# A change to a kernel

A Trainium2 kernel in Tile. Each change is traced through the code before it is run; then its result is given, and at the end why.

## The inputs

From the reference program:

~~~python
D_MODEL = 1024
BATCH = 1
SEQ = 256
DEPTH = 2
D_FF = 2816
NORM_EPS = 1e-6
FFN_RES_WEIGHT = 0.5
GM_WIDTH = 512
GM_GROUPS = 4
GM_CHUNK = 128
RET_HEADS = 4
RET_DK = 64
RET_DV = 128
RET_CHUNK = 128
NSA_HEADS = 8
NSA_KV = 2
NSA_REP = NSA_HEADS // NSA_KV
NSA_DH = 64
CMP_LEN = 32
CMP_STRIDE = 16
CMP_HIDDEN = 128
SLC_BLOCK = 64
N_SELECT = 16
WINDOW = 512
Q_BLOCK = 128
N_NSA_BRANCH = 3
N_MIXERS = 3
MIX_WIDTH = 512
IN_SPLITS = (GM_WIDTH, GM_WIDTH, RET_HEADS * RET_DK, RET_HEADS * RET_DK, RET_HEADS * RET_DV, RET_HEADS * RET_DV, NSA_HEADS * NSA_DH, 6 * NSA_KV * NSA_DH, N_NSA_BRANCH * NSA_HEADS)
D_IN = sum(IN_SPLITS)
BIG = 1e9
NEG = -1e30
kernel_name = 'hybrid_gmlp_retention_nsa_macaron'
_first_inputs = setup_inputs
_narrow_inputs = setup_inputs
~~~

The reference program's inputs, by name, type and shape:

~~~text
x: float32 [1, 256, 1024]
ffn1_norm: float32 [2, 1024]
ffn1_w1: float32 [2, 1024, 5632]
ffn1_w2: float32 [2, 2816, 1024]
mix_norm: float32 [2, 1024]
w_in: float32 [2, 1024, 3864]
gm_ln_g: float32 [2, 512]
gm_ln_b: float32 [2, 512]
gm_ws: float32 [2, 4, 128, 128]
gm_bs: float32 [2, 4, 128]
ret_gn_g: float32 [2, 512]
ret_gn_b: float32 [2, 512]
cmp_pos: float32 [2, 2, 32, 64]
cmp_w1: float32 [2, 2, 2048, 128]
cmp_w2: float32 [2, 2, 128, 64]
w_branch_out: float32 [2, 3, 512, 1024]
w_merge_gate: float32 [2, 1024, 3072]
b_merge_gate: float32 [2, 3072]
w_o: float32 [2, 1024, 1024]
ffn2_norm: float32 [2, 1024]
ffn2_w1: float32 [2, 1024, 5632]
ffn2_w2: float32 [2, 2816, 1024]
final_norm: float32 [1024]
~~~

## The kernel

This version passes the check below. Parts that the changes do not touch are left out, as marked.

~~~python
from contextlib import ExitStack
import concourse.bass as bass
import concourse.tile as tile
from concourse import mybir
from concourse._compat import with_exitstack
F32 = mybir.dt.float32
F32R = mybir.dt.float32r
AF = mybir.ActivationFunctionType
ALU = mybir.AluOpType
AX = mybir.AxisListType
L = 2
D = 1024
T = 256
FF = 2816
NJ = FF // 128
EPS = 1e-6
NEG = -1e30
GC = 0.7978845608028654
GS = 0.21145921592590802
W2_SPLIT = (8, 8, 6)
SLOT = 1024
TB = 6
CMPD = 9.0
G_S = 3.6
G_T = 2.2
CLK = [0]
@with_exitstack
# ... lines 28 to 47 left out
):
    nc = tc.nc
    PSUM = bass.MemoryType.PSUM
    const = ctx.enter_context(tc.tile_pool(name="const", bufs=1))
    ring = ctx.enter_context(tc.tile_pool(name="ring", bufs=1))
    act = ctx.enter_context(tc.tile_pool(name="act", bufs=1))
    ps = ctx.enter_context(tc.tile_pool(name="ps", bufs=1, space=PSUM))
    ctx.enter_context(tc.manual_schedule(engines={mybir.EngineType.PE}))
    uid = [0]
    def nm(s):
        uid[0] += 1
        return f"{s}_{uid[0]}"
    def ctile(shape, src, eng, name, bufs=1):
        t = const.tile(shape, F32, tag=name, name=nm(name), bufs=bufs)
        eng.dma_start(t, src)
        return t
    def s4(dt=F32R):
        return act.tile([128, 4, 256], dt, tag="s4", name=nm("s4"), bufs=12)
    def x8(tag, dt=F32R):
        return act.tile([128, 8, 256], dt, tag=tag, name=nm(tag), bufs=2)
    def t2(tag="t2", bufs=TB):
        return act.tile([128, 512], F32, tag=tag, name=nm(tag), bufs=bufs)
    def small(n, tag="small", bufs=24):
        return act.tile([128, n], F32, tag=tag, name=nm(tag), bufs=bufs)
    def pmm():
        return ps.tile([128, 512], F32, tag="mm", name=nm("mm"), bufs=3)
    def psc():
        return ps.tile([128, 512], F32, tag="sc", name=nm("sc"), bufs=3)
    def pso():
        return ps.tile([128, 512], F32, tag="o", name=nm("o"), bufs=2)
    V = nc.vector
    S = nc.scalar
    G = nc.gpsimd
    clk = [0.0]
    sides = []
    def mm(o, lhsT, rhs, start, stop):
        nc.tensor.matmul(o, lhsT=lhsT, rhs=rhs, start=start, stop=stop)
        n = 1
        for d in rhs.shape[1:]:
            n *= d
        if lhsT.dtype == F32R:
            clk[0] += max(n / 2400.0, 0.107) + 0.0025
        else:
            clk[0] += max(4 * n / 2400.0, 0.214)
    def transpose(o, i):
        nc.tensor.transpose(o, i, ident)
        clk[0] += 0.109
    class Side:
        def __init__(self, gen):
            self.gen, self.wake, self.done = gen, clk[0], False
        def ready(self):
            w_ = self.wake
            return w_() if callable(w_) else clk[0] >= w_
        def step(self):
            try:
                d = next(self.gen)
                self.wake = d if callable(d) else clk[0] + d
            except StopIteration:
                self.done = True
                sides.remove(self)
    def side(gen):
        sd = Side(gen)
        sides.append(sd)
        return sd
    def run_sides():
        for sd in list(sides):
            if not sd.done and sd.ready():
                sd.step()
    def finish(cond):
        while not cond():
            n = 0
            for sd in list(sides):
                if cond():
                    return
                if not sd.done and (not callable(sd.wake) or sd.wake()):
                    sd.step()
                    n += 1
            assert n
    woff = [0]
    def piece(kn, n, cuts=1, between=None):
        raw = ring.tile([128, SLOT], F32, tag="raw", name=nm("raw"), bufs=3)
        hi = ring.tile([128, SLOT], F32R, tag="hi", name=nm("hi"), bufs=4)
        lo = ring.tile([128, SLOT], F32R, tag="lo", name=nm("lo"), bufs=4)
        o, m = woff[0], kn * n
        woff[0] += 128 * m
        src = w[o:o + 128 * m].rearrange("(p f) -> p f", p=128)
        for c in range(cuts):
            if between:
                between(c)
            s_ = slice(c * m // cuts, (c + 1) * m // cuts)
            nc.sync.dma_start(raw[:, s_], src[:, s_])
            S.copy(hi[:, s_], raw[:, s_])
            V.tensor_tensor(out=lo[:, s_], in0=raw[:, s_], in1=hi[:, s_].bitcast(F32), op=ALU.subtract)
        h3 = hi[:, :m].rearrange("p (k n) -> p k n", n=n)
        l3 = lo[:, :m].rearrange("p (k n) -> p k n", n=n)
        return [(h3[:, k], l3[:, k]) for k in range(kn)]
    def mm_feat(o, wk, ak, first, last):
        n = len(wk)
        for i in range(n):
            wh, wl = wk[i]
            ah, al = ak[i]
            mm(o, lhsT=wh, rhs=ah, start=first and i == 0, stop=False)
            mm(o, lhsT=wh, rhs=al, start=False, stop=False)
            mm(o, lhsT=wl, rhs=ah, start=False, stop=last and i == n - 1)
            yield
    def mm_tok(o, wk, ak, half, first, last):
        n = len(wk)
        t = slice(half * 128, half * 128 + 128)
        for i in range(n):
            wh, wl = wk[i]
            ah, al = ak[i]
            mm(o, lhsT=ah[:, t], rhs=wh, start=first and i == 0, stop=False)
            mm(o, lhsT=ah[:, t], rhs=wl, start=False, stop=False)
            mm(o, lhsT=al[:, t], rhs=wh, start=False, stop=last and i == n - 1)
            yield
    C = {}
    g_norm = ctile([128, 7, 8], norms, nc.sync, "gnorm")
    xall = const.tile([128, 8, 256], F32, tag="x", name="x")
    xs = [xall[:, k] for k in range(8)]
    ones = const.tile([128, 128], F32, tag="ones", name="ones")
    G.memset(ones, 1.0)
    mhalf = const.tile([128, 4], F32, tag="mhalf", name="mhalf")
    G.memset(mhalf, -0.5)
    ident = None
    BF = mybir.dt.bfloat16
    def load_consts():
        C["alibi"] = const.tile([128, 8, 256], BF, tag="alibi", name="alibi")
        for i in range(2):
            tmp = s4(F32)
            nc.sync.dma_start(tmp, c_alibi[:, 4 * i:4 * i + 4])
            G.tensor_copy(C["alibi"][:, 4 * i:4 * i + 4], tmp)
        C["decay"] = ctile([128, 4, 256], c_decay, nc.sync, "decay")
        C["ccmp"] = ctile([128, 2, 2, 4, 2, 16], c_cmp, nc.sync, "ccmp")
        C["vm"] = ctile([128, 8], c_vm, nc.sync, "vm")
    def norm_begin(i):
        st = {"i": i, "n": 0, "q": []}
        if i < 6:
            st["h"], st["l"] = x8("xh"), x8("xl")
            st["a"] = [(st["h"][:, k], st["l"][:, k]) for k in range(8)]
        st["acc"] = act.tile([128, 256], F32, tag="acc", name=nm("acc"), bufs=1)
        return st
    def norm_tile(st, k):
        if st["i"] < 6:
            g = g_norm[:, st["i"], k:k + 1]
            S.activation(st["h"][:, k], xs[k], AF.Copy, scale=g)
            V.scalar_tensor_tensor(st["l"][:, k], xs[k], g, st["h"][:, k].bitcast(F32), op0=ALU.mult, op1=ALU.subtract)
        if st["n"] == 0:
            G.tensor_tensor(out=st["acc"], in0=xs[k], in1=xs[k], op=ALU.mult)
        else:
            q = act.tile([128, 256], F32, tag="sq", name=nm("sq"), bufs=1)
            G.tensor_tensor(out=q, in0=xs[k], in1=xs[k], op=ALU.mult)
            G.tensor_tensor(out=st["acc"], in0=st["acc"], in1=q, op=ALU.add)
        st["n"] += 1
    def norm_end(st, d0=4.0, d1=3.0):
        yield d0
        p = pso()
        for h in range(2):
            mm(p[:, h:h + 1], lhsT=st["acc"][:, h * 128:h * 128 + 128], rhs=ones[:, 0:1], start=True, stop=True)
        c = small(2, "col", 4)
        V.tensor_scalar(c, p[:, 0:2], 1.0 / D, EPS, op0=ALU.mult, op1=ALU.add)
        r = small(2, "rcol", 2)
        G.tensor_tensor(out=r, in0=c, in1=mhalf[:, 0:2], op=ALU.pow)
        dg = t2()[:, 0:256].rearrange("p (a b) -> p a b", a=2)
        for h in range(2):
            V.tensor_scalar(dg[:, h], ident, r[:, h:h + 1], None, op0=ALU.mult)
        yield d1
        q = pso()
        mm(q[:, 0:256], lhsT=ones, rhs=dg.rearrange("p a b -> p (a b)"), start=True, stop=True)
        R = act.tile([128, 256], F32, tag="R", name=nm("R"), bufs=2)
        V.tensor_copy(R, q[:, 0:256])
        st["r"], st["R"] = r, R
        for f in st["q"]:
            f()
    def when_scaled(st, f):
        if "R" in st:
            f()
        else:
            st["q"].append(f)
    def scaled(st):
        return lambda: "R" in st
    def x_update(d, p, nst):
        n = p.shape[-1] // 256
        xv = xall[:, d:d + n].rearrange("p a b -> p (a b)")
        V.scalar_tensor_tensor(xv, p, 0.5, xv, op0=ALU.mult, op1=ALU.add)
        for k in range(d, d + n):
            norm_tile(nst, k)
    def ffn(st, nxt, first=False, at4=None):
        hs = []
        t4 = []
        def evac(j, p):
            R2 = st["R"][:, None, :].to_broadcast([128, 2, 256])
            if j % 4 == 0:
                t4[:] = [s4(), s4()]
            h4, l4 = t4
            t, u = t2(), t2()
            t3 = t.rearrange("p (a b) -> p a b", a=2)
            V.tensor_tensor(out=t3, in0=p.rearrange("p (a b) -> p a b", a=2), in1=R2, op=ALU.mult)
            S.activation(u[:, 0:256], t[:, 0:256], AF.Silu)
            V.tensor_tensor(out=u[:, 256:512], in0=u[:, 0:256], in1=t[:, 256:512], op=ALU.mult)
            S.copy(h4[:, j % 4], u[:, 256:512])
            V.tensor_tensor(out=l4[:, j % 4], in0=u[:, 256:512], in1=h4[:, j % 4].bitcast(F32), op=ALU.subtract)
            hs.append((h4[:, j % 4], l4[:, j % 4]))
        for j in range(NJ):
            if j == 4 and at4:
                at4()
            p = pmm()
            for half in range(2):
                if first and j == 0 and half == 0:
                    def xload(c):
                        nc.sync.dma_start(xall[:, 2 * c:2 * c + 2], x[:, 2 * c:2 * c + 2])
                        for k in (2 * c, 2 * c + 1):
                            norm_tile(st, k)
                    wk = piece(8, 128, 4, xload)
                else:
                    wk = piece(8, 128)
                yield from mm_feat(p[:, half * 256:half * 256 + 256], wk, st["a"], True, True)
            when_scaled(st, lambda j=j, p=p: evac(j, p))
        if len(hs) < NJ:
            finish(scaled(st))
        nst = norm_begin(nxt)
        for d in range(8):
            if d % 2 == 0 or d == 7:
                p = pmm()
            o = p[:, d % 2 * 256:d % 2 * 256 + 256]
            k = 0
            for n in W2_SPLIT:
                wk = piece(n, 128)
                yield from mm_feat(o, wk, hs[k:k + n], k == 0, k + n == NJ)
                k += n
            if d >= 6:
                x_update(d, o, nst)
            elif d % 2:
                x_update(d - 1, p, nst)
        side(norm_end(nst))
        return nst
    def gelu2(z, o, n):
        q = t2()[:, :n]
        S.activation(q, z, AF.Square, scale=GS)
        V.scalar_tensor_tensor(q, q, 1.0, z, op0=ALU.add, op1=ALU.mult)
        S.activation(q, q, AF.Tanh, scale=GC)
        V.scalar_tensor_tensor(o, q, 1.0, z, op0=ALU.add, op1=ALU.mult)
    def params(l):
        P = {}
        P["lng"] = ctile([128, 2, 512], lnp[l:l + 1].to_broadcast([128, 2, 512]), nc.sync, "lng")
        P["bsb"] = ctile([128, 4, 128], bs[l:l + 1].to_broadcast([128, 4, 128]), nc.sync, "bsb")
        P["wt"] = ctile([128, 4, 128], wst[:, l], nc.sync, "wt")
        P["w2c"] = ctile([128, 192], cw2[:, l], nc.sync, "w2c")
        P["pos"] = ctile([128, 2, 16], cpos[:, l], nc.sync, "pos")
        P["gnc"] = ctile([128, 2, 4], gn[:, l], nc.sync, "gnc")
        P["bm"] = ctile([128, 24], bmg[:, l], nc.sync, "bm")
        V.tensor_scalar(P["bm"], P["bm"], 0.5, None, op0=ALU.mult)
        for g in range(4):
            G.tensor_tensor(out=P["wt"][:, g], in0=P["wt"][:, g], in1=tri, op=ALU.mult)
        return P
    def mixer(l, st, nxt, P):
        a = st["a"]
        lng, bsb, wt, w2c, pos, gnc, bm = (P[k] for k in ("lng", "bsb", "wt", "w2c", "pos", "gnc", "bm"))
# ... lines 305 to 311 left out
        QS = x8("xh").rearrange("p (g j) t -> p g j t", g=2)
        tb = x8("xl", F32)
        QZa = tb[:, 0:4].rearrange("p (b v) t -> p b v t", b=2)
        QZ = [QZa[:, b] for b in range(2)]
        kTr = [tb[:, 4], tb[:, 5]]
        vr = [tb[:, 6:8].rearrange("p a b -> p (a b)"), t2("vr2", 1)]
# ... lines 318 to 323 left out
        vls = s4(F32).rearrange("p a b -> p (a b)")
        gus = s4(F32).rearrange("p a b -> p (a b)")
        VZ = [s4().rearrange("p a b -> p (a b)").rearrange("p (k b c d) -> p k b c d", k=2, b=2, c=4) for _ in range(2)]
        for z in VZ:
            G.memset(z.bitcast(F32)[:, :, :, 1:3], 0.0)
        KS = [act.tile([128, 2, 528], F32R, tag=f"ks{i}", name=nm("ks"), bufs=1) for i in range(2)]
        for z in KS:
            G.memset(z.bitcast(F32)[:, :, 0:16], 0.0)
        HX = act.tile([128, 4, 2, 16], F32, tag="hx", name=nm("hx"), bufs=1)
        G.memset(HX, 0.0)
        VC = t2("vc", 1).rearrange("p (j c) -> p j c", j=4)
        yh, yl, ms = {}, {}, []
        ev = set()
        def has(*names):
            return lambda: all(n in ev for n in names)
        def mirror(t, lo, hi):
            f = t.bitcast(F32)
            nc.scalar.dma_start(f[64:128, 0, lo:hi], f[0:64, 0, lo:hi])
            nc.scalar.dma_start(f[0:64, 1, lo:hi], f[64:128, 1, lo:hi])
        def split_k(src, lo, hi):
            for v in range(2):
                s_ = slice(v * 64, v * 64 + 64)
                S.copy(KS[0][s_, v, lo:hi], src(v)[s_])
                V.tensor_tensor(out=KS[1][s_, v, lo:hi], in0=src(v)[s_], in1=KS[0][s_, v, lo:hi].bitcast(F32), op=ALU.subtract)
            for t in KS:
                mirror(t, lo, hi)
        cT = t2()
        def compress():
# ... lines 352 to 358 left out
            for i in range(2):
                X = t2()
# ... lines 361 to 367 left out
            for i in range(2):
                yield CMPD if i == 0 else 1.0
                p = psc()
                for k in range(16):
                    mm(p[:, 0:30], lhsT=c1[2 * i + k // 8][:, k % 8], rhs=Xs[i][:, k].rearrange("p v n -> p (v n)"), start=k == 0, stop=k == 15)
                h = small(64, "hid", 2)
                V.tensor_copy(h[:, 0:30], p[:, 0:30])
                gelu2(h[:, 0:30], h[:, 32:62], 30)
                hid.append(h[:, 32:62])
            for v in range(2):
                V.tensor_scalar(HX[:, :, v, 0:15], hid[1][:, None, v * 15:v * 15 + 15].to_broadcast([128, 4, 15]), 0.5, None, op0=ALU.mult)
            yield 5.0
            p = psc()
            mm(p[:, 0:30], lhsT=w2c[:, 0:128], rhs=hid[0], start=True, stop=True)
            kc = small(32, "hid", 2)
            V.tensor_scalar(kc[:, 0:30], p[:, 0:30], 0.5, None, op0=ALU.mult)
            split_k(lambda v: kc[:, v * 15:v * 15 + 15], 0, 15)
            p = psc()
            mm(p[:, 0:64], lhsT=HX.rearrange("p j g n -> p (j g n)"), rhs=w2c[:, 128:192], start=True, stop=True)
            V.tensor_tensor(out=VC.rearrange("p j (g d) -> p (j g) d", d=64), in0=p[:, None, 0:64].to_broadcast([128, 8, 64]),
                            in1=vm[:, :, None].to_broadcast([128, 8, 64]), op=ALU.mult)
            ev.add("cmp")
        gate = []
        os, scs = {}, {}
        def unit(qt, g):
            qs = slice(qt * 128, qt * 128 + 128)
            nk = 128 * (qt + 1)
            if g == 0:
                scs[qt] = act.tile([128, 128], F32, tag="scc", name=nm("scc"), bufs=2)
# ... lines 397 to 399 left out
            for j in range(4):
# ... lines 401 to 416 left out
                Pt = act.tile([128, 2, 256], F32, tag="P", name=nm("P"), bufs=5)
# ... lines 418 to 435 left out
            if g == 0:
                os[qt] = pso()
            o = os[qt]
            banks = [(b, kb) for b in range(2) for kb in range(qt + 1)]
            PT = {}
            def pv(n):
                b, kb = banks[n]
                ph, pl = PT.pop(n)
                vh, vl_ = (VZ[i][:, kb, b, 2 * g:2 * g + 2].rearrange("p c d -> p (c d)") for i in range(2))
                mm(o, lhsT=vh, rhs=ph, start=g == 0 and n == 0, stop=False)
                mm(o, lhsT=vl_, rhs=ph, start=False, stop=False)
                mm(o, lhsT=vh, rhs=pl, start=False, stop=False)
            for n, (b, kb) in enumerate(banks):
# ... lines 449 to 451 left out
                ph = act.tile([128, 512], F32R, tag="ph", name=nm("ph"), bufs=2)
                pl = act.tile([128, 512], F32R, tag="pl", name=nm("pl"), bufs=1)
# ... lines 454 to 461 left out
        def cmp_branch(qt):
# ... lines 463 to 478 left out
            p = psc()
            transpose(p[:, 0:128], sc)
            ct = act.tile([128, 128], F32, tag="sct", name=nm("sct"), bufs=1)
# ... lines 482 to 491 left out
        def attention():
            yield has("cmp", "q", "kz", "v")
            yield 4.0
            for qt in range(2):
                for g in range(2):
                    side(unit(qt, g))
                    yield has(f"s{qt}{g}")
                side(cmp_branch(qt))
        def retention():
            yield has("qr", "kr")
            yield 2.0
            AT = []
            for b in range(2):
                for jb in range(2):
                    ni = 256 - 128 * jb
                    p = psc()
# ... lines 508 to 517 left out
            for it in range(2):
                o = pso()
# ... lines 520 to 537 left out
                p = psc()
                y = t2()
                ts_ = slice(it * 128, it * 128 + 128)
                for h in range(4):
# ... lines 542 to 553 left out
        u2 = {}
        vl = []
        def gv_evac(pv):
            for h in range(2):
                z = t2()
                V.tensor_scalar(z, pv[h], st["r"][:, h:h + 1], None, op0=ALU.mult)
                v2 = vls[:, 512 * h:512 * h + 512]
                gelu2(z, v2, 512)
                stt = small(6, "bn", 2)
                mv = small(2)
                V.bn_stats(stt, v2)
                V.bn_aggr(mv, stt)
                rs = small(2)
                V.tensor_scalar(rs[:, 0:1], mv[:, 1:2], 4 * EPS, None, op0=ALU.add)
                G.tensor_tensor(out=rs[:, 1:2], in0=rs[:, 0:1], in1=mhalf[:, 0:1], op=ALU.pow)
                V.tensor_scalar(v2, v2, mv[:, 0:1], rs[:, 1:2], op0=ALU.subtract, op1=ALU.mult)
                G.tensor_tensor(out=v2, in0=v2, in1=lng[:, 0], op=ALU.mult)
                G.tensor_tensor(out=v2, in0=v2, in1=lng[:, 1], op=ALU.add)
                vl.append(v2)
        def gmlp(g, z):
            yield lambda: 0 in yh
            yield 2.5
            q = psc()
            for n in range(2):
                mm(q[:, n * 128:n * 128 + 128], lhsT=vl[n][:, g * 128:g * 128 + 128], rhs=wt[:, g], start=True, stop=True)
            y = t2()
            V.tensor_tensor(out=y[:, 0:256].rearrange("p (n t) -> p n t", n=2), in0=q[:, 0:256].rearrange("p (n t) -> p n t", n=2),
                            in1=bsb[:, g:g + 1].to_broadcast([128, 2, 128]), op=ALU.add)
            V.scalar_tensor_tensor(y[:, 256:512], y[:, 0:256], 0.5, z, op0=ALU.mult, op1=ALU.mult)
            S.copy(yh[0][:, g], y[:, 256:512])
            V.tensor_tensor(out=yl[0][:, g], in0=y[:, 256:512], in1=yh[0][:, g].bitcast(F32), op=ALU.subtract)
            ev.add(f"ya{g}")
# ... lines 586 to 588 left out
        def feat(n, f):
            for j in range(0, n, 2):
                p = pmm()
                for i in range(2):
                    wk = piece(8, 128)
                    yield from mm_feat(p[:, i * 256:i * 256 + 256], wk, a, True, True)
                when_scaled(st, lambda j=j, p=p: f(j, p.rearrange("p (a b) -> p a b", a=2)))
        def R2():
            return st["R"][:, None, :].to_broadcast([128, 2, 256])
        def tok(nc_, n, f):
            pv = [pmm(), pmm()]
            cuts = (3, 3, 2) if n > 256 else (4, 4)
            for c in range(nc_):
                k = 0
                for m in cuts:
                    wk = piece(m, n)
                    for h in range(2):
                        yield from mm_tok(pv[h][:, c * n:c * n + n], wk, a[k:k + m], h, k == 0, k + m == 8)
                    k += m
            when_scaled(st, lambda: f(pv))
        def f_c(i, o):
            V.tensor_tensor(out=cT.rearrange("p (a b) -> p a b", a=2), in0=o, in1=R2(), op=ALU.mult)
            ev.add("cT")
        def f_qr(j, o):
            for v in range(2):
                s_ = slice(v * 64, v * 64 + 64)
                V.tensor_tensor(out=QZa[s_, :, v], in0=o[s_], in1=R2()[s_], op=ALU.mult)
            ev.add("qr")
        def f_k(j, o):
            kf = t2()
            V.tensor_tensor(out=kf.rearrange("p (a b) -> p a b", a=2), in0=o, in1=R2(), op=ALU.mult)
            split_k(lambda v: kf, 16, 528)
            ev.add("kz")
        def f_v(pv):
            for h in range(2):
                t = t2()
                V.tensor_scalar(t[:, 0:280], pv[h][:, 0:280], st["r"][:, h:h + 1], None, op0=ALU.mult)
                t4 = t[:, 0:256].rearrange("p (b c d) -> p b c d", b=2, c=2)
                for b in range(2):
                    S.copy(VZ[0][:, h, b, 0:4:3], t4[:, b])
                    V.tensor_tensor(out=VZ[1][:, h, b, 0:4:3], in0=t4[:, b], in1=VZ[0][:, h, b, 0:4:3].bitcast(F32), op=ALU.subtract)
                gt = small(24, "gate", 2)
                S.activation(gt, t[:, 256:280], AF.Tanh, scale=0.5)
                V.tensor_scalar(gt, gt, 0.5, 0.5, op0=ALU.mult, op1=ALU.add)
                gate.append(gt.rearrange("p (h b) -> p h b", b=3))
            ev.add("v")
        def f_q(j, o):
            qf = t2()
            q3 = qf.rearrange("p (a b) -> p a b", a=2)
            V.scalar_tensor_tensor(q3, o, 0.125, R2(), op0=ALU.mult, op1=ALU.mult)
            ql = act.tile([128, 2, 256], F32R, tag="ql", name=nm("ql"), bufs=1)
            for v in range(2):
                s_ = slice(v * 64, v * 64 + 64)
                S.copy(QS[s_, v, j:j + 2], q3[s_])
                V.tensor_tensor(out=ql[s_], in0=q3[s_], in1=QS[s_, v, j:j + 2].bitcast(F32), op=ALU.subtract)
            f = QS.bitcast(F32)
            nc.scalar.dma_start(f[64:128, 0, j:j + 2], ql.bitcast(F32)[0:64])
            nc.scalar.dma_start(f[0:64, 1, j:j + 2], ql.bitcast(F32)[64:128])
            if j == 2:
                ev.add("q")
        def f_kr(b, o):
            V.tensor_tensor(out=tb[:, 4:6], in0=o, in1=R2(), op=ALU.mult)
            ev.add("kr")
        def f_vr(pv):
            for h in range(2):
                V.tensor_scalar(vr[h], pv[h], st["r"][:, h:h + 1], None, op0=ALU.mult)
            ev.add("vr")
        def f_g(j, o):
            z, t = t2(), t2()
            V.tensor_tensor(out=z.rearrange("p (a b) -> p a b", a=2), in0=o, in1=R2(), op=ALU.mult)
            S.activation(t, z, AF.Tanh, scale=0.5)
            V.scalar_tensor_tensor(sg[:, j:j + 2].rearrange("p a b -> p (a b)"), t, 1.0, z, op0=ALU.add, op1=ALU.mult)
            if j == 2:
                ev.add("sg")
        def f_u(g, o):
            z = t2()
            V.tensor_tensor(out=z.rearrange("p (a b) -> p a b", a=2), in0=o, in1=R2(), op=ALU.mult)
            gu = gus[:, 256 * g:256 * g + 512]
            gelu2(z, gu, 512)
            side(gmlp(g, gu[:, 0:256]))
            side(gmlp(g + 1, gu[:, 256:512]))
        yield from feat(2, f_c)
        yield from feat(2, f_k)
        yield from tok(1, 280, f_v)
        yield from feat(4, f_q)
        yield from tok(2, 256, gv_evac)
        yield from feat(2, f_qr)
        yield from feat(2, f_kr)
        yield from tok(2, 256, f_vr)
        yield from feat(4, f_g)
        yield from feat(4, f_u)
        def gates(idx):
            p = pmm()
            for n, i in enumerate(idx):
                wk = piece(8, 128)
                yield from mm_feat(p[:, n * 256:n * 256 + 256], wk, a, True, True)
            t = t2("tg", 2)
            V.tensor_tensor(out=t.rearrange("p (a b) -> p a b", a=2), in0=p.rearrange("p (a b) -> p a b", a=2), in1=R2(), op=ALU.mult)
            for n, i in enumerate(idx):
                h = t[:, n * 256:n * 256 + 256]
                S.activation(h, h, AF.Tanh, scale=0.5, bias=bm[:, i:i + 1])
            return t
        def outs(pairs, wks):
            p = pmm()
            for n, (b, d) in enumerate(pairs):
                yield from mm_feat(p[:, n * 256:n * 256 + 256], wks[n], [(yh[b][:, k], yl[b][:, k]) for k in range(4)], True, True)
            return p
# ... lines 696 to 711 left out
        def split_mix(d, n):
            src = mv_[d // 4][:, d % 4 * 256:(d % 4 + n) * 256]
            h = mx_["h"][:, d:d + n].rearrange("p a b -> p (a b)")
            S.copy(h, src)
            V.tensor_tensor(out=mx_["l"][:, d:d + n].rearrange("p a b -> p (a b)"), in0=src, in1=h.bitcast(F32), op=ALU.subtract)
# ... lines 717 to 744 left out
        mh, ml = mx_["h"], mx_["l"]
        nst = norm_begin(nxt)
        for d in range(8):
            if d % 2 == 0 or d == 7:
                p = pmm()
            wk = piece(8, 128)
            o = p[:, d % 2 * 256:d % 2 * 256 + 256]
            yield from mm_feat(o, wk, [(mh[:, k], ml[:, k]) for k in range(8)], True, True)
            if d >= 6:
                x_update(d, o, nst)
            elif d % 2:
                x_update(d - 1, p, nst)
        side(norm_end(nst))
        return nst
    def drive(gen):
        while True:
            try:
                next(gen)
            except StopIteration as e:
                return e.value
            run_sides()
    sq3 = None
    st = norm_begin(0)
    sq3 = const.tile([128, 2, 128], F32, tag="sq3", name="sq3")
    ident, tri = sq3[:, 0, :], sq3[:, 1, :]
    pr = [None]
    first = True
    for l in range(L):
        if l == 0:
            def after_x():
                pass
            g = ffn(st, 1, True, lambda: (load_consts(), pr.__setitem__(0, params(0))))
            started = [False]
            def run():
                r = None
                n = 0
                while True:
                    try:
                        next(g)
                    except StopIteration as e:
                        return e.value
                    if n == 0:
                        nc.sync.dma_start(sq3, c_sq)
                        side(norm_end(st, 1.0, 3.0))
                    n += 1
                    run_sides()
            st = run()
        else:
            st = drive(ffn(st, 3 * l + 1, False, lambda: pr.__setitem__(0, params(l))))
        st = drive(mixer(l, st, 3 * l + 2, pr[0]))
        st = drive(ffn(st, 3 * l + 3))
    finish(scaled(st))
    CLK[0] = clk[0]
    for k in range(8):
        t = t2()
        V.scalar_tensor_tensor(t[:, 0:256], xs[k], g_norm[:, 6, k:k + 1], st["R"], op0=ALU.mult, op1=ALU.mult)
        nc.sync.dma_start(out[:, k], t[:, 0:256])
def _lay_out(inp):
# ... lines 803 to 805 left out
    parts = []
    def put(m, kn):
        n = m.shape[1]
        for k in range(0, m.shape[0], kn * 128):
            b = m[k:k + kn * 128].reshape(-1, 128, n)
            parts.append(b.transpose(1, 0, 2).reshape(-1))
    def put_w2(m):
        for d in range(8):
            k = 0
            for n in W2_SPLIT:
                put(m[k * 128:(k + n) * 128, d * 128:(d + 1) * 128], n)
                k += n
    def put_w1(m):
        for j in range(NJ):
            put(m[:, j * 128:(j + 1) * 128], 8)
            put(m[:, FF + j * 128:FF + (j + 1) * 128], 8)
    for l in range(L):
        put_w1(a["ffn1_w1"][l])
        put_w2(a["ffn1_w2"][l])
        wi = a["w_in"][l]
# ... lines 826 to 832 left out
        for j in range(4):
            put(q[:, :, j].reshape(D, 128), 8)
        for c in range(2):
            put(wi[:, 512 + c * 256:768 + c * 256], 4)
        for c in range(4):
            put(wi[:, 1024 + c * 128:1152 + c * 128], 8)
        for c in range(2):
            put(wi[:, 1536 + c * 256:1792 + c * 256], 4)
        for c in range(4):
            put(wi[:, 2048 + c * 128:2176 + c * 128], 8)
        for c in range(4):
            put(wi[:, c * 128:c * 128 + 128], 8)
# ... lines 845 to 847 left out
        def put_gate(c):
            put(a["w_merge_gate"][l][:, c * 128:c * 128 + 128], 8)
# ... lines 850 to 882 left out
    sq = np.zeros((128, 2, 128), f)
# ... lines 884 to 897 left out
    for qt in range(2):
# ... lines 899 to 908 left out
_ORDER = ["w", "x", "norms", "gn", "bmg", "lnp", "bs", "wst", "cw1", "cw2", "cpos", "c_sq", "c_alibi", "c_decay", "c_cmp", "c_vm"]
def kernel(**inputs):
# ... lines 911 to 916 left out
    for name in _ORDER:
        v = laid[name]
        arrays[f"in_{name}_dram"] = v
        args.append(nc.dram_tensor(f"in_{name}_dram", v.shape, mybir.dt.from_np(v.dtype), kind="ExternalInput").ap())
    args.append(nc.dram_tensor("out_0_dram", (128, 8, T), F32, kind="ExternalOutput").ap())
# ... lines 922 to 927 left out
~~~

## The check

Each version is built for the chip and then run in the instruction-level simulator with its race detector on. The run must end, and the outputs must be finite and agree with the reference within bounds. A version can fail by a data race, a semaphore race, a deadlock, NaN or inf, wrong values, a read of memory that it has not written, or a refusal by the build. The simulator fills memory that was never written with NaN and refuses most reads of bytes that still belong to an earlier tile. Tile gives a tile its slot at its first write; tiles of one tag take their slots in the order in which the code first writes them, while other ready work may be reordered; a deadlock over slots is found when the kernel is built. The race detector takes semaphore waits and drains, with what follows from them, as order. Queue order serves between TensorE's matmuls and transposes, except in the row-tile case below; on another engine it does not order a compute instruction's write after an earlier compute instruction's read, whatever the distance. It also counts as data races, when nothing orders them, two engines on one PSUM bank and 32-partition quadrant, reads included; two matmuls from different row tiles of one tiling mode into one bank and quadrant; and two Pool instructions in which different Q7 cores both read or both write the same 16 partitions, the cores being counted from each operand's start partition. A wait on an engine's compute instruction covers its earlier compute instructions. Most reads of SBUF or PSUM bytes last written under another tensor's name are refused, padding included.

## Change 1, to the kernel above

~~~diff
--- before.py
+++ after.py
@@ -21,9 +21,17 @@
 SLOT = 1024
 TB = 6
 CMPD = 9.0
-G_S = 3.6
-G_T = 2.2
+G_S = 5.0
+G_T = 3.0
 CLK = [0]
+AHEAD = 2
+PLO = 2
+def _pieces():
+    w1 = [(8, 128)] * (2 * NJ)
+    w2 = [(k, 128) for k in W2_SPLIT] * 8
+    win = [(8, 128)] * 4 + [(3, 280), (3, 280), (2, 280)] + [(8, 128)] * 8 + [(4, 256)] * 8 + [(8, 128)] * 8
+    merge = [(8, 128)] * (24 + 8 + 4)
+    return (w1 + w2 + win + merge + [(8, 128)] * 8 + w1 + w2) * L
 @with_exitstack
 def tile_hybrid_block(
     ctx: ExitStack,
@@ -70,11 +78,13 @@
     def small(n, tag="small", bufs=24):
         return act.tile([128, n], F32, tag=tag, name=nm(tag), bufs=bufs)
     def pmm():
-        return ps.tile([128, 512], F32, tag="mm", name=nm("mm"), bufs=3)
+        return ps.tile([128, 512], F32, tag="mm", name=nm("mm"), bufs=2)
     def psc():
         return ps.tile([128, 512], F32, tag="sc", name=nm("sc"), bufs=3)
     def pso():
-        return ps.tile([128, 512], F32, tag="o", name=nm("o"), bufs=2)
+        return ps.tile([128, 512], F32, tag="o", name=nm("o"), bufs=1)
+    def pms():
+        return ps.tile([128, 512], F32, tag="ms", name=nm("ms"), bufs=2)
     V = nc.vector
     S = nc.scalar
     G = nc.gpsimd
@@ -124,7 +134,11 @@
                     n += 1
             assert n
     woff = [0]
-    def piece(kn, n, cuts=1, between=None):
+    specs = _pieces()
+    pool_lo = [0]
+    queue = []
+    def issue(cuts=1, between=None):
+        kn, n = specs[len(queue)]
         raw = ring.tile([128, SLOT], F32, tag="raw", name=nm("raw"), bufs=3)
         hi = ring.tile([128, SLOT], F32R, tag="hi", name=nm("hi"), bufs=4)
         lo = ring.tile([128, SLOT], F32R, tag="lo", name=nm("lo"), bufs=4)
@@ -137,10 +151,22 @@
             s_ = slice(c * m // cuts, (c + 1) * m // cuts)
             nc.sync.dma_start(raw[:, s_], src[:, s_])
             S.copy(hi[:, s_], raw[:, s_])
-            V.tensor_tensor(out=lo[:, s_], in0=raw[:, s_], in1=hi[:, s_].bitcast(F32), op=ALU.subtract)
+            e = G if pool_lo[0] and len(queue) % pool_lo[0] == 0 else V
+            e.tensor_tensor(out=lo[:, s_], in0=raw[:, s_], in1=hi[:, s_].bitcast(F32), op=ALU.subtract)
         h3 = hi[:, :m].rearrange("p (k n) -> p k n", n=n)
         l3 = lo[:, :m].rearrange("p (k n) -> p k n", n=n)
-        return [(h3[:, k], l3[:, k]) for k in range(kn)]
+        queue.append([(h3[:, k], l3[:, k]) for k in range(kn)])
+    used = [0]
+    def piece(kn, n, cuts=1, between=None, ahead=AHEAD):
+        if between:
+            issue(cuts, between)
+        i = used[0]
+        while len(queue) < len(specs) and len(queue) <= i + ahead:
+            issue()
+        used[0] += 1
+        assert specs[i] == (kn, n)
+        r, queue[i] = queue[i], None
+        return r
     def mm_feat(o, wk, ak, first, last):
         n = len(wk)
         for i in range(n):
@@ -150,6 +176,11 @@
             mm(o, lhsT=wh, rhs=al, start=False, stop=False)
             mm(o, lhsT=wl, rhs=ah, start=False, stop=last and i == n - 1)
             yield
+    def mm_pair(os_, wks, ak):
+        n = len(ak)
+        for i0, i1 in ((0, n - 2), (n - 2, n)):
+            for o, wk in zip(os_, wks):
+                yield from mm_feat(o, wk[i0:i1], ak[i0:i1], i0 == 0, i1 == n)
     def mm_tok(o, wk, ak, half, first, last):
         n = len(wk)
         t = slice(half * 128, half * 128 + 128)
@@ -161,14 +192,18 @@
             mm(o, lhsT=al[:, t], rhs=wh, start=False, stop=last and i == n - 1)
             yield
     C = {}
-    g_norm = ctile([128, 7, 8], norms, nc.sync, "gnorm")
+    g_norm = const.tile([128, 7, 8], F32, tag="gnorm", name="gnorm")
+    nc.scalar.dma_start(g_norm, norms)
     xall = const.tile([128, 8, 256], F32, tag="x", name="x")
     xs = [xall[:, k] for k in range(8)]
     ones = const.tile([128, 128], F32, tag="ones", name="ones")
     G.memset(ones, 1.0)
     mhalf = const.tile([128, 4], F32, tag="mhalf", name="mhalf")
     G.memset(mhalf, -0.5)
-    ident = None
+    S.activation(mhalf[:, 2:4], mhalf[:, 0:2], AF.Copy)
+    wp = pso()
+    for i in range(8):
+        nc.tensor.matmul(wp[:, 0:128], lhsT=ones, rhs=ones, start=True, stop=True)
     BF = mybir.dt.bfloat16
     def load_consts():
         C["alibi"] = const.tile([128, 8, 256], BF, tag="alibi", name="alibi")
@@ -191,31 +226,38 @@
             g = g_norm[:, st["i"], k:k + 1]
             S.activation(st["h"][:, k], xs[k], AF.Copy, scale=g)
             V.scalar_tensor_tensor(st["l"][:, k], xs[k], g, st["h"][:, k].bitcast(F32), op0=ALU.mult, op1=ALU.subtract)
+        last = st["n"] == 7
         if st["n"] == 0:
             G.tensor_tensor(out=st["acc"], in0=xs[k], in1=xs[k], op=ALU.mult)
         else:
-            q = act.tile([128, 256], F32, tag="sq", name=nm("sq"), bufs=1)
-            G.tensor_tensor(out=q, in0=xs[k], in1=xs[k], op=ALU.mult)
-            G.tensor_tensor(out=st["acc"], in0=st["acc"], in1=q, op=ALU.add)
+            q = act.tile([128, 256], F32, tag="sq", name=nm("sq"), bufs=2)
+            if last or st["i"] == 0:
+                S.activation(q, xs[k], AF.Square)
+            else:
+                G.tensor_tensor(out=q, in0=xs[k], in1=xs[k], op=ALU.mult)
+            (V if last else G).tensor_tensor(out=st["acc"], in0=st["acc"], in1=q, op=ALU.add)
         st["n"] += 1
-    def norm_end(st, d0=4.0, d1=3.0):
+    def norm_end(st, d0=3.0, d1=2.5):
         yield d0
-        p = pso()
+        p = pms()
         for h in range(2):
             mm(p[:, h:h + 1], lhsT=st["acc"][:, h * 128:h * 128 + 128], rhs=ones[:, 0:1], start=True, stop=True)
-        c = small(2, "col", 4)
+        c = small(2, "col", 2)
         V.tensor_scalar(c, p[:, 0:2], 1.0 / D, EPS, op0=ALU.mult, op1=ALU.add)
         r = small(2, "rcol", 2)
         G.tensor_tensor(out=r, in0=c, in1=mhalf[:, 0:2], op=ALU.pow)
         dg = t2()[:, 0:256].rearrange("p (a b) -> p a b", a=2)
-        for h in range(2):
-            V.tensor_scalar(dg[:, h], ident, r[:, h:h + 1], None, op0=ALU.mult)
+        V.tensor_tensor(out=dg, in0=ident[:, None, :].to_broadcast([128, 2, 128]), in1=r[:, :, None].to_broadcast([128, 2, 128]), op=ALU.mult)
         yield d1
-        q = pso()
+        q = pms()
         mm(q[:, 0:256], lhsT=ones, rhs=dg.rearrange("p a b -> p (a b)"), start=True, stop=True)
-        R = act.tile([128, 256], F32, tag="R", name=nm("R"), bufs=2)
-        V.tensor_copy(R, q[:, 0:256])
-        st["r"], st["R"] = r, R
+        st["r"] = r
+        if st["i"] < 6:
+            R = act.tile([128, 256], F32, tag="R", name=nm("R"), bufs=2)
+            V.tensor_copy(R, q[:, 0:256])
+            st["R"] = R
+        else:
+            st["R"] = q[:, 0:256]
         for f in st["q"]:
             f()
     def when_scaled(st, f):
@@ -241,7 +283,11 @@
             h4, l4 = t4
             t, u = t2(), t2()
             t3 = t.rearrange("p (a b) -> p a b", a=2)
-            V.tensor_tensor(out=t3, in0=p.rearrange("p (a b) -> p a b", a=2), in1=R2, op=ALU.mult)
+            if isinstance(p, tuple):
+                for n in range(2):
+                    V.tensor_tensor(out=t3[:, n], in0=p[n][:, 0:256], in1=st["R"], op=ALU.mult)
+            else:
+                V.tensor_tensor(out=t3, in0=p.rearrange("p (a b) -> p a b", a=2), in1=R2, op=ALU.mult)
             S.activation(u[:, 0:256], t[:, 0:256], AF.Silu)
             V.tensor_tensor(out=u[:, 256:512], in0=u[:, 0:256], in1=t[:, 256:512], op=ALU.mult)
             S.copy(h4[:, j % 4], u[:, 256:512])
@@ -250,8 +296,14 @@
         for j in range(NJ):
             if j == 4 and at4:
                 at4()
-            p = pmm()
+            p = pmm() if j % 2 == 0 else psc()
+            if j == 0 and not first:
+                wks = [piece(8, 128), piece(8, 128)]
+                p = (p, psc())
+                yield from mm_pair([p[0][:, 0:256], p[1][:, 0:256]], wks, st["a"])
             for half in range(2):
+                if j == 0 and not first:
+                    break
                 if first and j == 0 and half == 0:
                     def xload(c):
                         nc.sync.dma_start(xall[:, 2 * c:2 * c + 2], x[:, 2 * c:2 * c + 2])
@@ -367,7 +419,7 @@
                 Xs.append(X4)
             for i in range(2):
                 yield CMPD if i == 0 else 1.0
-                p = psc()
+                p = pms()
                 for k in range(16):
                     mm(p[:, 0:30], lhsT=c1[2 * i + k // 8][:, k % 8], rhs=Xs[i][:, k].rearrange("p v n -> p (v n)"), start=k == 0, stop=k == 15)
                 h = small(64, "hid", 2)
@@ -377,12 +429,12 @@
             for v in range(2):
                 V.tensor_scalar(HX[:, :, v, 0:15], hid[1][:, None, v * 15:v * 15 + 15].to_broadcast([128, 4, 15]), 0.5, None, op0=ALU.mult)
             yield 5.0
-            p = psc()
+            p = pms()
             mm(p[:, 0:30], lhsT=w2c[:, 0:128], rhs=hid[0], start=True, stop=True)
             kc = small(32, "hid", 2)
             V.tensor_scalar(kc[:, 0:30], p[:, 0:30], 0.5, None, op0=ALU.mult)
             split_k(lambda v: kc[:, v * 15:v * 15 + 15], 0, 15)
-            p = psc()
+            p = pms()
             mm(p[:, 0:64], lhsT=HX.rearrange("p j g n -> p (j g n)"), rhs=w2c[:, 128:192], start=True, stop=True)
             V.tensor_tensor(out=VC.rearrange("p j (g d) -> p (j g) d", d=64), in0=p[:, None, 0:64].to_broadcast([128, 8, 64]),
                             in1=vm[:, :, None].to_broadcast([128, 8, 64]), op=ALU.mult)
@@ -434,6 +486,8 @@
             ev.add(f"s{qt}{g}")
             yield 2.5
             if g == 0:
+                if qt == 1:
+                    yield has("yc0")
                 os[qt] = pso()
             o = os[qt]
             banks = [(b, kb) for b in range(2) for kb in range(qt + 1)]
@@ -476,7 +530,7 @@
                             in1=gate[qt][:, :, 0].rearrange("p (g j) -> p g j", g=2), op=ALU.mult)
             V.tensor_tensor(out=s3, in0=s3, in1=sm[:, :, None].to_broadcast([128, 8, 16]), op=ALU.mult)
             yield 5.0
-            p = psc()
+            p = pms()
             transpose(p[:, 0:128], sc)
             ct = act.tile([128, 128], F32, tag="sct", name=nm("sct"), bufs=1)
             S.copy(ct, p[:, 0:128])
@@ -504,7 +558,7 @@
             for b in range(2):
                 for jb in range(2):
                     ni = 256 - 128 * jb
-                    p = psc()
+                    p = pms()
                     p3 = p[:, 0:2 * ni].rearrange("p (h i) -> p h i", h=2)
                     mm(p3, lhsT=kTr[b][:, jb * 128:jb * 128 + 128], rhs=QZ[b][:, :, jb * 128:256], start=True, stop=True)
                     A3 = ATs[b].rearrange("p a b -> p (a b)")[:, 512 * jb:512 * jb + 2 * ni].rearrange("p (h i) -> p h i", h=2)
@@ -516,7 +570,7 @@
             for k in (1, 0):
                 yh[k], yl[k] = s4(), s4()
             for it in range(2):
-                o = pso()
+                o = pms()
                 for h in range(4):
                     for jb in range(it + 1):
                         mm(o[:, h * 128:h * 128 + 128], lhsT=AT[2 * (h // 2) + jb][:, h % 2, (it - jb) * 128:(it - jb) * 128 + 128],
@@ -535,7 +589,7 @@
                     V.tensor_scalar(yn[:, h * 128:h * 128 + 128], o[:, h * 128:h * 128 + 128], mv3[:, h, 0:1], rs[:, 4 + h:5 + h],
                                     op0=ALU.subtract, op1=ALU.mult)
                 yield 7.0
-                p = psc()
+                p = pms()
                 y = t2()
                 ts_ = slice(it * 128, it * 128 + 128)
                 for h in range(4):
@@ -553,27 +607,32 @@
             ev.update(("yb", "yalloc"))
         u2 = {}
         vl = []
-        def gv_evac(pv):
-            for h in range(2):
-                z = t2()
-                V.tensor_scalar(z, pv[h], st["r"][:, h:h + 1], None, op0=ALU.mult)
-                v2 = vls[:, 512 * h:512 * h + 512]
-                gelu2(z, v2, 512)
-                stt = small(6, "bn", 2)
-                mv = small(2)
-                V.bn_stats(stt, v2)
-                V.bn_aggr(mv, stt)
-                rs = small(2)
-                V.tensor_scalar(rs[:, 0:1], mv[:, 1:2], 4 * EPS, None, op0=ALU.add)
-                G.tensor_tensor(out=rs[:, 1:2], in0=rs[:, 0:1], in1=mhalf[:, 0:1], op=ALU.pow)
-                V.tensor_scalar(v2, v2, mv[:, 0:1], rs[:, 1:2], op0=ALU.subtract, op1=ALU.mult)
-                G.tensor_tensor(out=v2, in0=v2, in1=lng[:, 0], op=ALU.mult)
-                G.tensor_tensor(out=v2, in0=v2, in1=lng[:, 1], op=ALU.add)
-                vl.append(v2)
+        def gv_evac(c):
+            def f(p):
+                for h in range(2):
+                    V.tensor_scalar(vls[:, 512 * h + c * 256:512 * h + c * 256 + 256], p[:, h * 256:h * 256 + 256], st["r"][:, h:h + 1], None, op0=ALU.mult)
+                if c:
+                    for h in range(2):
+                        gv_norm(h)
+            return f
+        def gv_norm(h):
+            v2 = vls[:, 512 * h:512 * h + 512]
+            gelu2(v2, v2, 512)
+            stt = small(6, "bn", 2)
+            mv = small(2)
+            V.bn_stats(stt, v2)
+            V.bn_aggr(mv, stt)
+            rs = small(2)
+            V.tensor_scalar(rs[:, 0:1], mv[:, 1:2], 4 * EPS, None, op0=ALU.add)
+            G.tensor_tensor(out=rs[:, 1:2], in0=rs[:, 0:1], in1=mhalf[:, 0:1], op=ALU.pow)
+            V.tensor_scalar(v2, v2, mv[:, 0:1], rs[:, 1:2], op0=ALU.subtract, op1=ALU.mult)
+            G.tensor_tensor(out=v2, in0=v2, in1=lng[:, 0], op=ALU.mult)
+            G.tensor_tensor(out=v2, in0=v2, in1=lng[:, 1], op=ALU.add)
+            vl.append(v2)
         def gmlp(g, z):
             yield lambda: 0 in yh
             yield 2.5
-            q = psc()
+            q = pms()
             for n in range(2):
                 mm(q[:, n * 128:n * 128 + 128], lhsT=vl[n][:, g * 128:g * 128 + 128], rhs=wt[:, g], start=True, stop=True)
             y = t2()
@@ -589,25 +648,36 @@
         def feat(n, f):
             for j in range(0, n, 2):
                 p = pmm()
-                for i in range(2):
-                    wk = piece(8, 128)
-                    yield from mm_feat(p[:, i * 256:i * 256 + 256], wk, a, True, True)
+                if f is f_c:
+                    p = (p[:, 0:256], psc()[:, 0:256])
+                    wks = [piece(8, 128), piece(8, 128)]
+                    yield from mm_pair(p, wks, a)
+                    when_scaled(st, lambda p=p: f_c(0, p))
+                    return
+                else:
+                    for i in range(2):
+                        wk = piece(8, 128)
+                        yield from mm_feat(p[:, i * 256:i * 256 + 256], wk, a, True, True)
                 when_scaled(st, lambda j=j, p=p: f(j, p.rearrange("p (a b) -> p a b", a=2)))
         def R2():
             return st["R"][:, None, :].to_broadcast([128, 2, 256])
-        def tok(nc_, n, f):
-            pv = [pmm(), pmm()]
-            cuts = (3, 3, 2) if n > 256 else (4, 4)
-            for c in range(nc_):
-                k = 0
-                for m in cuts:
-                    wk = piece(m, n)
-                    for h in range(2):
-                        yield from mm_tok(pv[h][:, c * n:c * n + n], wk, a[k:k + m], h, k == 0, k + m == 8)
-                    k += m
-            when_scaled(st, lambda: f(pv))
+        def tok(cuts, n, f):
+            wk = []
+            for i, m in enumerate(cuts):
+                wk += piece(m, n, ahead=min(AHEAD, 3 - i))
+            if n > 256:
+                for h in range(2):
+                    p = pmm() if h else psc()
+                    yield from mm_tok(p[:, 0:n], wk, a, h, True, True)
+                    when_scaled(st, lambda h=h, p=p: f(h, p))
+            else:
+                p = pmm()
+                for h in range(2):
+                    yield from mm_tok(p[:, h * n:h * n + n], wk, a, h, True, True)
+                when_scaled(st, lambda: f(p))
         def f_c(i, o):
-            V.tensor_tensor(out=cT.rearrange("p (a b) -> p a b", a=2), in0=o, in1=R2(), op=ALU.mult)
+            for n in range(2):
+                V.tensor_tensor(out=cT[:, n * 256:n * 256 + 256], in0=o[n], in1=st["R"], op=ALU.mult)
             ev.add("cT")
         def f_qr(j, o):
             for v in range(2):
@@ -619,19 +689,19 @@
             V.tensor_tensor(out=kf.rearrange("p (a b) -> p a b", a=2), in0=o, in1=R2(), op=ALU.mult)
             split_k(lambda v: kf, 16, 528)
             ev.add("kz")
-        def f_v(pv):
-            for h in range(2):
-                t = t2()
-                V.tensor_scalar(t[:, 0:280], pv[h][:, 0:280], st["r"][:, h:h + 1], None, op0=ALU.mult)
-                t4 = t[:, 0:256].rearrange("p (b c d) -> p b c d", b=2, c=2)
-                for b in range(2):
-                    S.copy(VZ[0][:, h, b, 0:4:3], t4[:, b])
-                    V.tensor_tensor(out=VZ[1][:, h, b, 0:4:3], in0=t4[:, b], in1=VZ[0][:, h, b, 0:4:3].bitcast(F32), op=ALU.subtract)
-                gt = small(24, "gate", 2)
-                S.activation(gt, t[:, 256:280], AF.Tanh, scale=0.5)
-                V.tensor_scalar(gt, gt, 0.5, 0.5, op0=ALU.mult, op1=ALU.add)
-                gate.append(gt.rearrange("p (h b) -> p h b", b=3))
-            ev.add("v")
+        def f_v(h, p):
+            t = t2()
+            V.tensor_scalar(t[:, 0:280], p[:, 0:280], st["r"][:, h:h + 1], None, op0=ALU.mult)
+            t4 = t[:, 0:256].rearrange("p (b c d) -> p b c d", b=2, c=2)
+            for b in range(2):
+                S.copy(VZ[0][:, h, b, 0:4:3], t4[:, b])
+                V.tensor_tensor(out=VZ[1][:, h, b, 0:4:3], in0=t4[:, b], in1=VZ[0][:, h, b, 0:4:3].bitcast(F32), op=ALU.subtract)
+            gt = small(24, "gate", 2)
+            S.activation(gt, t[:, 256:280], AF.Tanh, scale=0.5)
+            V.tensor_scalar(gt, gt, 0.5, 0.5, op0=ALU.mult, op1=ALU.add)
+            gate.append(gt.rearrange("p (h b) -> p h b", b=3))
+            if h:
+                ev.add("v")
         def f_q(j, o):
             qf = t2()
             q3 = qf.rearrange("p (a b) -> p a b", a=2)
@@ -649,10 +719,13 @@
         def f_kr(b, o):
             V.tensor_tensor(out=tb[:, 4:6], in0=o, in1=R2(), op=ALU.mult)
             ev.add("kr")
-        def f_vr(pv):
-            for h in range(2):
-                V.tensor_scalar(vr[h], pv[h], st["r"][:, h:h + 1], None, op0=ALU.mult)
-            ev.add("vr")
+        def f_vr(c):
+            def f(p):
+                for h in range(2):
+                    V.tensor_scalar(vr[h][:, c * 256:c * 256 + 256], p[:, h * 256:h * 256 + 256], st["r"][:, h:h + 1], None, op0=ALU.mult)
+                if c:
+                    ev.add("vr")
+            return f
         def f_g(j, o):
             z, t = t2(), t2()
             V.tensor_tensor(out=z.rearrange("p (a b) -> p a b", a=2), in0=o, in1=R2(), op=ALU.mult)
@@ -669,12 +742,14 @@
             side(gmlp(g + 1, gu[:, 256:512]))
         yield from feat(2, f_c)
         yield from feat(2, f_k)
-        yield from tok(1, 280, f_v)
+        yield from tok((3, 3, 2), 280, f_v)
         yield from feat(4, f_q)
-        yield from tok(2, 256, gv_evac)
         yield from feat(2, f_qr)
         yield from feat(2, f_kr)
-        yield from tok(2, 256, f_vr)
+        for c in range(2):
+            yield from tok((4, 4), 256, f_vr(c))
+        for c in range(2):
+            yield from tok((4, 4), 256, gv_evac(c))
         yield from feat(4, f_g)
         yield from feat(4, f_u)
         def gates(idx):
@@ -744,14 +819,22 @@
             t_prev = t_next
         mh, ml = mx_["h"], mx_["l"]
         nst = norm_begin(nxt)
+        mk = [(mh[:, k], ml[:, k]) for k in range(8)]
         for d in range(8):
             if d % 2 == 0 or d == 7:
                 p = pmm()
-            wk = piece(8, 128)
-            o = p[:, d % 2 * 256:d % 2 * 256 + 256]
-            yield from mm_feat(o, wk, [(mh[:, k], ml[:, k]) for k in range(8)], True, True)
+            if d != 1:
+                o = p[:, d % 2 * 256:d % 2 * 256 + 256]
+            if d == 0:
+                p = (p[:, 0:256], psc()[:, 0:256])
+                yield from mm_pair(p, [piece(8, 128), piece(8, 128)], mk)
+            elif d > 1:
+                yield from mm_feat(o, piece(8, 128), mk, True, True)
             if d >= 6:
                 x_update(d, o, nst)
+            elif d == 1:
+                x_update(0, p[0], nst)
+                x_update(1, p[1], nst)
             elif d % 2:
                 x_update(d - 1, p, nst)
         side(norm_end(nst))
@@ -785,20 +868,25 @@
                         return e.value
                     if n == 0:
                         nc.sync.dma_start(sq3, c_sq)
-                        side(norm_end(st, 1.0, 3.0))
+                        side(norm_end(st, 9.5, 2.5))
                     n += 1
                     run_sides()
             st = run()
         else:
             st = drive(ffn(st, 3 * l + 1, False, lambda: pr.__setitem__(0, params(l))))
+        pool_lo[0] = PLO
         st = drive(mixer(l, st, 3 * l + 2, pr[0]))
+        pool_lo[0] = 0
         st = drive(ffn(st, 3 * l + 3))
     finish(scaled(st))
     CLK[0] = clk[0]
-    for k in range(8):
+    R2 = st["R"][:, None, :].to_broadcast([128, 2, 256])
+    for k in range(0, 8, 2):
         t = t2()
-        V.scalar_tensor_tensor(t[:, 0:256], xs[k], g_norm[:, 6, k:k + 1], st["R"], op0=ALU.mult, op1=ALU.mult)
-        nc.sync.dma_start(out[:, k], t[:, 0:256])
+        for n in range(2):
+            S.activation(t[:, n * 256:n * 256 + 256], xs[k + n], AF.Copy, scale=g_norm[:, 6, k + n:k + n + 1])
+        V.tensor_tensor(out=t.rearrange("p (a b) -> p a b", a=2), in0=t.rearrange("p (a b) -> p a b", a=2), in1=R2, op=ALU.mult)
+        nc.sync.dma_start(out[:, k:k + 2], t.rearrange("p (a b) -> p a b", a=2))
 def _lay_out(inp):
     import numpy as np
     f = np.float32
@@ -832,12 +920,12 @@
         q = wi[:, 2560:3072].reshape(D, 2, 4, 64)
         for j in range(4):
             put(q[:, :, j].reshape(D, 128), 8)
-        for c in range(2):
-            put(wi[:, 512 + c * 256:768 + c * 256], 4)
         for c in range(4):
             put(wi[:, 1024 + c * 128:1152 + c * 128], 8)
         for c in range(2):
             put(wi[:, 1536 + c * 256:1792 + c * 256], 4)
+        for c in range(2):
+            put(wi[:, 512 + c * 256:768 + c * 256], 4)
         for c in range(4):
             put(wi[:, 2048 + c * 128:2176 + c * 128], 8)
         for c in range(4):
~~~

### Trace

1. The diff, hunk by hunk.
- Constants: `G_S`, `G_T`, `AHEAD`, `PLO` and the table `_pieces()`.
- PSUM tags: mm 3→2, o 2→1, new ms 2, sc stays 3.
- `piece` becomes `issue` plus a queue. `lo` may be computed on Pool. The ring tags stay raw 3, hi 4, lo 4.
- `mm_pair` is new.
- Start: `g_norm` loads on the scalar queue, a Copy goes into `mhalf[:, 2:4]`, and eight warm-up matmuls write `wp`.
- Norm: sq bufs 2, Square on ScalarE, the last add on VectorE, one broadcast multiply for `dg`, and `R` left in PSUM for i=6.
- `ffn`: the first pair goes to mm and sc tiles, and odd j uses sc.
- Compress, cmp_branch, retention and gmlp use ms. `unit` waits for `yc0`.
- `gv_evac`, `tok`, `f_c`, `f_v` and `f_vr` are rewritten, and vr moves before gv.
- Merge output starts with a pair. The final scaling goes two tiles at a time. `_lay_out` moves the gv columns.

2. PSUM total: mm 2 + sc 3 + o 1 + ms 2 = 8 tiles of 2 KiB. That is the 8 banks exactly, so the space fits.

3. Does the spec table match consumption? `ffn` takes 22·2 pieces of (8,128), then 8 times (8, 8, 6). The mixer takes f_c 2, f_k 2, then (3,280),(3,280),(2,280), then q 4, qr 2, kr 2 = 8. Then come vr 2·2 and gv 2·2 = 8 of (4,256), then g 4 and u 4 = 8. `gates` covers 24 columns. The out projections hold 3·8·4 = 96 blocks = 12 pieces, matching 8+4. The merge output is 8. The printed layout order is q, 1024–1535 (qr, kr), 1536–2047 (vr), 512–1023 (gv), 2048 (g), 0 (u), the same order. The largest piece is 8·128 = 1024 = `SLOT`; 3·280 = 840.

4. Does prefetch deadlock on four hi/lo slots? A plain `piece` at index i issues through i+2, whose slot belonged to i−2, already consumed by earlier PE code. First call: `between` issues 0, then 1 and 2. Pair at i, i+1: the second call issues i+3, whose slot belonged to i−1, consumed. `tok` with (3,3,2): ahead is 2, 2, 1, reaching i+2, i+3, i+3, so the live set is i..i+3, exactly four. `tok` with (4,4) reaches i+3. The next plain call at i+3 issues i+5 over i+1, consumed. raw needs only the split of the tile three back. These close. The merge loop's own `piece` calls for `outs` are left out, so whether one is held across `gates` cannot be checked.

5. Is the Pool subtraction legal? `e.tensor_tensor(out=lo..., in0=raw..., in1=hi...)` touches SBUF only, with both inputs at partition 0 over 128 partitions. Each Q7 core keeps its own 16. Tile adds the cross-engine waits to ScalarE's `hi` and to PE.

6. Could `mm_pair` spoil accumulation? It runs k 0..5 for both outputs, then k 6..7 for both, so both groups are open at once. The Trainium skill's PSUM page says that a second group's first matmul clears the bits of the whole bank. In `ffn` the outputs are `p[0]` from mm and `p[1]` from `psc()`. In `f_c` and in the merge at d=0 they are again one mm and one sc tile. Separate banks, so no bits are lost. Start is true only for k=0, stop only for k=7. In `tok` with n=256 the h=1 group opens in the same bank after h=0 has finished all eight k, so its data stays.

7. Do deferred evacuations starve mm (2) or sc (3)? One 256-column matmul costs 0.1095 on `clk`, so a piece is 2.63 and one j is 5.26. First FFN: norm_end steps at about 9.8 and 12.8, inside j=2 (10.5–15.8). By then j=0 and j=2 hold mm and j=1 holds sc. The mm tile for j=4 comes after evac(0) is emitted. Later FFNs: R is emitted about 3.0+0.4+2.5 = 6 after the start, in j=1, with one mm and two sc tiles held. Mixer: f_c holds one mm and one sc, f_k one mm, and R arrives during f_k, before f_v takes its next mm. No cycle appears.

8. Does ms (2) form a cycle in fixed PE order? norm_end reads p before it yields. Compress issues 16 matmuls and the reading copy with no yield between. gmlp writes and reads q in one step. The printed part of retention normalises `o` into `yn` before `yield 7.0`, then takes p. A yield inside the left-out lines, with `o` half written, is not visible.

9. The single o bank: `wp` is written by PE only and has no later accessor, so it releases. Its operand `ones` has been memset. `os[0]` must be drained before `os[1]`. `yield has("yc0")` precedes the `pso()` of qt=1. Could unit(1,1) reach `o = os[qt]` first? It would need its whole score stage and 2.5 more while unit(1,0) still waits. unit(0,1) has only two PV banks left once s01 is set, while unit(1,0) must first issue four score steps, so yc0 should come earlier. The line that adds `yc0` is left out in cmp_branch or unit.

10. Norm changes. `ident = None` is removed, but `ident, tri = sq3...` is assigned before any side runs. `sq3` is loaded after the first trip, and norm_end(0) reads it at about 9.8, with Tile's dependency. The `acc` chain G…G then V is ordered by dependencies. The 2-entry col tag holds short-lived values. `mhalf[:, 2:4]` receives −0.5 again, so any pow reading four columns keeps its exponent.

11. gv: `vls` slices 512h+256c receive p[:, 256h:256h+256], all four written before `gv_norm`. `gelu2(v2, v2, 512)` writes z only in its last instruction, element on element; `q` is a separate t2. `gv_norm` runs before f_u creates gmlp, so `vl` has both entries. f_vr writes all 512 columns of both `vr` before `ev.add("vr")`. The lambda over p in `tok` sees a p never reassigned.

12. s4 has 12 slots, and moving vr ahead lets vls be written later. By clock, compress (about 6+9+1+5 plus matmuls) ends before kr at about 37, so its tiles release before retention. The exact s4 population is in left-out lines.

13. Merge: d=0 sets p to a tuple, d=1 takes no piece, and `x_update(0, p[0])` and `x_update(1, p[1])` each have n=1. d=2..7 take six pieces, 8 in all. Final: `st["R"]` is PSUM and is the only PSUM input of the VectorE multiply; t is SBUF, fully written by two Copies. `out[:, k:k+2]` for k=0,2,4,6 covers all eight.

14. Weighing: no printed line gives a certain fault. The riskiest new access is the prefetched write of `hi`/`lo` while three tok pieces are held, closed by `ahead=min(AHEAD, 3 - i)`. Next is the single o bank, closed by `yield has("yc0")`. What remains is a slot cycle in the left-out merge or retention lines. The forecast is a pass, with deadlock the main alternative.

Verdict before the run: it passes the check (chance of passing: 70 in 100).

### Result

The version passed the check.

## Why change 1 passed

A near version deadlocked:

~~~text
DeadlockException: Deadlock detected!
Tile ks_1506_10239 (needed by I-10241, InstMemset from kernel.py::383) is waiting for a slot of tag 'ks0' of pool 'act' (bufs=1); all of that tag's slots are held by ks_348_2455.
Tile ks_1507_10240 (needed by I-10242, InstMemset from kernel.py::383) is waiting for a slot of tag 'ks1' of pool 'act' (bufs=1); all of that tag's slots are held by ks_349_2456.
Tile hx_1508_10243 (needed by I-10244, InstMemset from kernel.py::385) is waiting for a slot of tag 'hx' of pool 'act' (bufs=1); all of that tag's slots are held by hx_350_2459.
[cut]
~~~

From that version to this one:

~~~diff
--- before.py
+++ after.py
@@ -22,9 +22,9 @@
 TB = 6
 CMPD = 9.0
-G_S = 5.5
+G_S = 5.0
 G_T = 3.0
 CLK = [0]
 AHEAD = 2
-PLO = 4
+PLO = 2
 def _pieces():
     w1 = [(8, 128)] * (2 * NJ)
@@ -158,9 +158,9 @@
         queue.append([(h3[:, k], l3[:, k]) for k in range(kn)])
     used = [0]
-    def piece(kn, n, cuts=1, between=None):
+    def piece(kn, n, cuts=1, between=None, ahead=AHEAD):
         if between:
             issue(cuts, between)
         i = used[0]
-        while len(queue) < len(specs) and len(queue) <= i + AHEAD:
+        while len(queue) < len(specs) and len(queue) <= i + ahead:
             issue()
         used[0] += 1
@@ -297,5 +297,5 @@
             if j == 4 and at4:
                 at4()
-            p = pmm()
+            p = pmm() if j % 2 == 0 else psc()
             if j == 0 and not first:
                 wks = [piece(8, 128), piece(8, 128)]
@@ -608,18 +608,15 @@
         u2 = {}
         vl = []
-        zs = {}
         def gv_evac(c):
             def f(p):
-                if c == 0:
-                    zs[0], zs[1] = t2(), t2()
                 for h in range(2):
-                    V.tensor_scalar(zs[h][:, c * 256:c * 256 + 256], p[:, h * 256:h * 256 + 256], st["r"][:, h:h + 1], None, op0=ALU.mult)
+                    V.tensor_scalar(vls[:, 512 * h + c * 256:512 * h + c * 256 + 256], p[:, h * 256:h * 256 + 256], st["r"][:, h:h + 1], None, op0=ALU.mult)
                 if c:
                     for h in range(2):
-                        gv_norm(h, zs[h])
+                        gv_norm(h)
             return f
-        def gv_norm(h, z):
+        def gv_norm(h):
             v2 = vls[:, 512 * h:512 * h + 512]
-            gelu2(z, v2, 512)
+            gelu2(v2, v2, 512)
             stt = small(6, "bn", 2)
             mv = small(2)
@@ -667,6 +664,6 @@
         def tok(cuts, n, f):
             wk = []
-            for m in cuts:
-                wk += piece(m, n)
+            for i, m in enumerate(cuts):
+                wk += piece(m, n, ahead=min(AHEAD, 3 - i))
             if n > 256:
                 for h in range(2):
~~~

The weakest place is the first FFN. PSUM tag `mm` drops to two slots, while every `when_scaled` evacuation waits for `R`. One j costs 2 · 24 · 0.1095 = 5.26 on the clock, so j=2 starts at 10.5. `side(norm_end(st, 9.5, 2.5))` wakes near 9.8 and emits its `R` matmul near 12.8, inside j=2. PE order is manual.

In the near version each j took `pmm()`. The first matmul of j=2 therefore needed the slot of j=0. That slot is freed only by `evac(0)`, which needs `R`, whose matmul stands later on PE: a cycle. Here `p = pmm() if j % 2 == 0 else psc()` puts j=0 and j=2 on `mm` and j=1 on `sc`, and `R` arrives before j=4.

The message names `ks0`, `ks1` and `hx`: the later layer's memsets wait for tiles that appear to be the earlier layer's. The earlier layer's memsets need nothing from the FFN, so they can run and take slots that are never released. This is likely a consequence, since the rest is cut. `G_S`, `PLO`, the prefetch cap and the removed `zs` tiles differ too; none was run alone. The deciding rule, slot at first write against fixed PE order, comes from the check's statement and the code.

On a chip. No chip run of this version is shown, and a pass in the simulator leaves that open.

The trace in hindsight. The forecast was right. Step 7 decided it: it counts the held `mm` and `sc` tiles against the time of `R`. One detail there is false: "at about 9.8 and 12.8, inside j=2 (10.5–15.8)". 9.8 lies in j=1 (5.3–10.5); only 12.8 lies in j=2, and the slot count stands. Step 14 ranks the `hi`/`lo` prefetch as riskiest, though the PSUM slots of step 7 carry the certain cycle in the near version. Steps 4, 8, 9 and 12 leaned on left-out lines of the merge, retention, unit, `yc0` and the s4 population; the pass settles those deadlock doubts for this build.

To carry over. When a PSUM tag loses slots and evacuations are deferred behind a side generator, count by the clock how many tiles of that tag are first written in fixed PE order before the matmul that frees them, above all in the first FFN, whose delays differ.
